# A change to a kernel

A Trainium2 kernel in raw Bass. Each change is traced through the code before it is run; then its result is given, and at the end why.

## The inputs

From the reference program:

~~~python
D_MODEL = 1024
BATCH = 1
SEQ = 512
DEPTH = 1
DEC_BATCH = 1
DEC_SEQ = 32
PAST_LEN = 1024
CHUNK = 64
Q_BLOCK = 128
EPS = 1e-6
ROPE_THETA = 10000.0
A_WIDTH = D_MODEL // 2
A_HD = 64
A_HEADS = A_WIDTH // A_HD
A_KV = 2
IDX_HEADS = 4
IDX_DIM = 64
INDEX_TOPK = 256
B_WIDTH = D_MODEL - A_WIDTH
B_HEADS = 4
B_DV = B_WIDTH // B_HEADS
B_DK = B_DV // 2
GATE_RANK = 16
GATE_TAU = 16.0
N_EXPERTS = 32
TOP_K = 4
D_FF = D_MODEL
SWIGLU_LIMIT = 7.0
SWIGLU_ALPHA = 1.702
MOE_BLOCK = 128
IN_WIDTHS = (A_HEADS * A_HD, A_KV * A_HD, A_KV * A_HD, IDX_HEADS * IDX_DIM, IDX_DIM, IDX_HEADS,
             B_HEADS * B_DK, B_HEADS * B_DK, B_HEADS * B_DV, GATE_RANK, B_WIDTH)
D_IN = sum(IN_WIDTHS)
kernel_name = 'hybrid_dsa_gla_moe_stream_step'
_drawn_inputs = setup_inputs
def setup_inputs(seed: int = 0) -> dict:
    key = jax.random.key(seed)
    ks = jax.random.split(key, 32)
    def nrm(k, shape, scale):
        return jax.random.normal(k, shape, jnp.float32) * scale
    d_mix = A_WIDTH + B_WIDTH
    return {
        'x_prompt': nrm(ks[0], (BATCH, SEQ, D_MODEL), 1.0),
        'x_sample': nrm(ks[1], (DEC_BATCH, DEC_SEQ, D_MODEL), 1.0),
        'cache_k': nrm(ks[2], (DEPTH, DEC_BATCH, PAST_LEN, A_KV, A_HD), 1.0),
        'cache_v': nrm(ks[3], (DEPTH, DEC_BATCH, PAST_LEN, A_KV, A_HD), 1.0),
        'cache_kidx': nrm(ks[4], (DEPTH, DEC_BATCH, PAST_LEN, IDX_DIM), 1.0),
        'state_gla': nrm(ks[5], (DEPTH, DEC_BATCH, B_HEADS, B_DK, B_DV), 0.3),
        'c_prompt': nrm(ks[6], (BATCH, D_MODEL), 1.0),
        'c_sample': nrm(ks[7], (DEC_BATCH, D_MODEL), 1.0),
        'w_mod': nrm(ks[8], (DEPTH, D_MODEL, 6 * D_MODEL), 0.5 * D_MODEL ** -0.5),
        'b_mod': nrm(ks[9], (DEPTH, 6 * D_MODEL), 0.02),
        'g_mix': 1.0 + nrm(ks[10], (DEPTH, D_MODEL), 0.02),
        'g_ffn': 1.0 + nrm(ks[11], (DEPTH, D_MODEL), 0.02),
        'w_in': nrm(ks[12], (DEPTH, D_MODEL, D_IN), D_MODEL ** -0.5),
        'gla_w_gate': nrm(ks[13], (DEPTH, GATE_RANK, B_HEADS * B_DK), GATE_RANK ** -0.5),
        'gla_b_gate': nrm(ks[14], (DEPTH, B_HEADS * B_DK), 0.1),
        'gla_g_out': 1.0 + nrm(ks[15], (DEPTH, B_DV), 0.02),
        'w_out': nrm(ks[16], (DEPTH, d_mix, D_MODEL), d_mix ** -0.5),
        'w_router': nrm(ks[17], (DEPTH, D_MODEL, N_EXPERTS), D_MODEL ** -0.5),
        'b_router': nrm(ks[18], (DEPTH, N_EXPERTS), 0.01),
        'w_gate_up': nrm(ks[19], (DEPTH, N_EXPERTS, D_MODEL, 2 * D_FF), D_MODEL ** -0.5),
        'b_gate_up': nrm(ks[20], (DEPTH, N_EXPERTS, 2 * D_FF), 0.01),
        'w_down': nrm(ks[21], (DEPTH, N_EXPERTS, D_FF, D_MODEL), D_FF ** -0.5),
        'b_down': nrm(ks[22], (DEPTH, N_EXPERTS, D_MODEL), 0.01),
        'w_mod_final': nrm(ks[23], (D_MODEL, 2 * D_MODEL), 0.5 * D_MODEL ** -0.5),
        'b_mod_final': nrm(ks[24], (2 * D_MODEL,), 0.02),
        'g_final': 1.0 + nrm(ks[25], (D_MODEL,), 0.02),
    }
def setup_inputs(seed=0):
    import zlib
    import numpy as np
    out = dict(_drawn_inputs(seed))
    spreads = {}
    factors = {'state_gla': 3.443,
     'g_ffn': 3.746,
     'gla_g_out': 8.0,
     'b_router': 6.035,
     'b_gate_up': 8.0,
     'b_down': 64.0,
     'g_final': 8.437,
     'b_mod_final': 2.897}
    for name, (base, spread) in spreads.items():
        noise = np.random.default_rng([zlib.crc32(name.encode()), seed]).standard_normal(out[name].shape)
        drawn = base * np.exp(spread * noise) if base else spread * noise
        out[name] = __import__('jax').numpy.asarray(drawn.astype(out[name].dtype))
    for name, factor in factors.items():
        out[name] = (out[name] * factor).astype(out[name].dtype)
    return out
~~~

## The kernel

This version passes the check below. Parts that the changes do not touch are left out, as marked.

~~~python
from contextlib import ExitStack
import concourse.bass as bass
from concourse import mybir
F32 = mybir.dt.float32
I32 = mybir.dt.int32
U32 = mybir.dt.uint32
ALU = mybir.AluOpType
ACT = mybir.ActivationFunctionType
AX = mybir.AxisListType
P = 128
D = 1024
KD = D // P
SEQ, DEC, PAST = 512, 32, 1024
NTOK = SEQ + DEC
T = 5
ROWS = [P, P, P, P, DEC]
TOK = [0, 128, 256, 384, 512]
SAMPLE = 4
HD = 64
NH, NIH, NBH, DV = 8, 4, 4, 128
NKEYS = [128, 256, 384, 512, PAST + DEC]
TOPK_PROMPT, TOPK_SAMPLE = min(256, SEQ // 4), min(256, (PAST + DEC) // 4)
CHUNK = 64
NE, TOPE = 32, 4
GT = 32
WIDE, NARROW, LARGEST = 22, 9, 22
GROUPS = [3] * WIDE + [4] + [2] * NARROW
FIRST = [sum(GROUPS[:b]) for b in range(NE + 1)]
GMAX = max(GROUPS)
NB = FIRST[NE]
NOV = 57
NG = NB + NOV
TABW = NG + GMAX
NO_ROW = (1 << 20) - 1
BLOCKS = NTOK // GT
AHEAD = 2
EPS = 1e-6
NEG = -3.0e38
MASKED = -1.0e30
CW = 512
SLOT = KD * CW
FRONT_RING = 3
GUC, DNC = 4, 2
QUARTERS, QW = 4, D // 4
LIMIT, ALPHA = 7.0, 1.702
QA, KA, VA, QI, KI, WI, QG, KG, VG, LR, RG = 0, 512, 640, 768, 1024, 1088, 1092, 1348, 1604, 2116, 2132
ORDER = [SAMPLE, 0, 1, 2, 3]
PAIRS = NH // 2
UNITS = [(SAMPLE, 0), (SAMPLE, 1)] + [(t, h) for t in range(4) for h in range(PAIRS)]
LAST = [PAIRS - 1] * 4 + [1]
NORM_VAR = ("pv", 2, 1)
NORM_USE = [("pv", 2, 2), ("pv", 2, 3), ("pv", 3, 0), ("pv", 3, 1), ("pv", 3, 2)]
UNIT = {x: u for u, x in enumerate(UNITS)}
SEG = NKEYS[SAMPLE] // 4
EARLY_MODS, MODS = 4, 16
def front_chunks():
    c = [("mod", n) for n in range(EARLY_MODS)]
    c += [(x, 0) for x in ("qi", "kv", "qa", "qkg", "vg", "rg")]
    c += [("mod", n) for n in range(EARLY_MODS, MODS)]
    return c + [("out", 0), ("out", 1)]
def top_k_plan():
    plan = {}
    def after(step, *atoms):
        plan.setdefault(step, []).extend(atoms)
# ... lines 65 to 125 left out
STEPS = steps()
TOP_K = top_k_plan()
JOB = {s: j for j, s in enumerate(STEPS)}
NJOBS = len(STEPS)
class Carver:
    def __init__(self, ap, words):
        self.ap, self.at, self.words = ap, 0, words
    def take(self, words):
        assert self.at + words <= self.words, (self.at, words, self.words)
        self.at += words
        return self.ap[:, self.at - words:self.at]
def build(nc, a, outs):
# ... lines 138 to 140 left out
    with ctx:
        def sem(name):
            return ctx.enter_context(nc.semaphore(name))
        def dram(name, shape, dt=F32):
            return nc.dram_tensor(name, shape, dt, kind="Internal").ap()
# ... lines 146 to 150 left out
        RAW, KEEP, WORK = 3 * SLOT, 1340, 27176
        keep_t = ctx.enter_context(nc.sbuf_tensor("keep", [P, KEEP], F32))
        AREA = RAW + FRONT_RING * SLOT + WORK
        with ExitStack() as front:
            raw_ring = front.enter_context(nc.sbuf_tensor("raw_ring", [P, RAW], F32))
            ring = front.enter_context(nc.sbuf_tensor("front_ring", [P, FRONT_RING * SLOT], F32))
            work_t = front.enter_context(nc.sbuf_tensor("work", [P, WORK], F32))
        with ExitStack() as experts:
            EX_WORDS, EX_TABLES = 9344, 9048
            assert (2 * GUC + DNC) * SLOT + EX_WORDS <= AREA
            gu0_t = experts.enter_context(nc.sbuf_tensor("gu_even", [P, GUC * SLOT], F32))
            dn_t = experts.enter_context(nc.sbuf_tensor("down_w", [P, DNC * SLOT], F32))
            gu1_t = experts.enter_context(nc.sbuf_tensor("gu_odd", [P, GUC * SLOT], F32))
            ex_t = experts.enter_context(nc.sbuf_tensor("expert_work", [P, EX_WORDS], F32))
        EARLY_AT = (GUC + DNC) * SLOT
        FIN_WORDS = EARLY_AT + GUC * SLOT
        with nc.sbuf_tensor("final_work", [P, FIN_WORDS], F32) as fin_t:
            pass
        psum = ctx.enter_context(nc.psum_tensor("psum", [P, 8, 512], F32))
        def wslot(n):
            return ring[:, n * SLOT:(n + 1) * SLOT].rearrange("p (k n) -> p k n", k=KD)
        def gu_slot(par, c):
            return (gu0_t, gu1_t)[par][:, c * SLOT:(c + 1) * SLOT].rearrange("p (k n) -> p k n", k=2)
        def dn_slot(c):
            return dn_t[:, c * SLOT:(c + 1) * SLOT].rearrange("p (k n) -> p k n", k=4)
        keep = Carver(keep_t, KEEP)
        ident = keep.take(P)
        before = keep.take(P)
# ... lines 179 to 192 left out
        by_place = keep.take(NE).bitcast(I32)
# ... lines 194 to 229 left out
        STAGE = 9280
# ... lines 231 to 291 left out
        first_of, limit_of, place_of, tie = op.take(NE), op.take(NE), op.take(NE), op.take(NE)
# ... lines 293 to 332 left out
        loaded = [sem(f"loaded{n}") for n in range(FRONT_RING)]
        gu_in = [[sem(f"gu_in{par}{c}") for c in range(GUC)] for par in range(2)]
        dn_in = [sem(f"dn_in{c}") for c in range(DNC)]
        gu_ready, gu_done = sem("gu_ready"), sem("gu_done")
        dn_ready, dn_done = sem("dn_ready"), sem("dn_done")
        consts = sem("consts")
        c_in, x_in, cache_in, tabs_in = sem("c_in"), sem("x_in"), sem("cache_in"), sem("tabs_in")
# ... lines 340 to 369 left out
        gathered, xgT_ready = sem("gathered"), sem("xgT_ready")
# ... lines 371 to 382 left out
        FIN_DMAS = 7 + T
# ... lines 384 to 387 left out
        def note(eng, s):
            eng.sem_inc(s, 1)
        ROWS_S_DMAS, ROW_DMAS, ROUTER_DMAS, ROW_MODS = 4, 4, 2, 10
        BIAS_DMAS = 2
        class Order:
            def __init__(self, eng, s):
                self.eng, self.s, self.n = eng, s, 0
            def __call__(self, ins):
                self.n = self.n + 1
                ins.then_inc(self.s, 1)
                self.eng.wait_ge(self.s, self.n)
        def bank(j, b=0):
            return psum[:, 2 * (j % 4) + b, :]
        def group(j):
            return psum[:, 2 * (j % 4):2 * (j % 4) + 2, :].rearrange("p b n -> p (b n)")
        def down_sum(g_):
            return psum[:, GMAX + g_, 0:QW]
        SPAN = {"qi": 81, "kv": 64, "qa": P, "vg": P, "rg": P, "y": P}
        def halves(ap):
            return ap.rearrange("p (b n) -> p b n", b=2)
        def turned(j):
            return psum[:, 2 * (j % 4):2 * (j % 4) + 2, 0:NTOK // 2]
        def filled(eng, j):
            eng.wait_ge(psum_filled, j + 1)
        def in_sbuf(eng, step):
            j = JOB[step]
            eng.wait_ge(psum_drained[j % 4], j // 4 + 1)
        def free_group(eng, j):
            if j >= 4:
                eng.wait_ge(psum_drained[j % 4], j // 4)
        chunks = front_chunks()
        CH = {c: n for n, c in enumerate(chunks)}
        NCH = len(chunks)
# ... lines 421 to 435 left out
        def chunk_in(eng, c):
            eng.wait_ge(loaded[CH[c] % FRONT_RING], need[CH[c]])
# ... lines 438 to 444 left out
        def x_rows(t):
            return x_s if t == SAMPLE else x_p[TOK[t]:TOK[t] + P, :]
# ... lines 447 to 461 left out
        def _(sp):
            sp.dma_start(bias64[0:48, :], a["b_mod"][0].rearrange("(m n) -> m n", n=P)).then_inc(bias_rows_in, 16)
            sp.dma_start(bias64[48:64, :], a["b_mod_final"].rearrange("(m n) -> m n", n=P)).then_inc(bias_rows_in, 16)
            for n, c in enumerate(chunks):
# ... lines 466 to 469 left out
                for at_, w, src in chunk_cols(c):
                    sp.dma_start(wslot(s)[:, :, at_:at_ + w], src).then_inc(loaded[s], 16)
                if c == ("mod", 3):
                    sp.dma_start(ckidx, a["cache_kidx"][0, 0].rearrange("(t p) n -> p t n", p=P)).then_inc(kidx_in, 16)
# ... lines 474 to 481 left out
            def load_gu(par, c, e):
                src = w_gu[bass.ds(e, 1), :, 2 * c:2 * c + 2, :].rearrange("e p k n -> p (e k) n")
                sp.dma_start(gu_slot(par, c), src).then_inc(gu_in[par][c], 16)
            def load_dn(c, e):
                src = w_dn[bass.ds(e, 1), :, 4 * c:4 * c + 4, :].rearrange("e p k n -> p (e k) n")
                sp.dma_start(dn_slot(c), src).then_inc(dn_in[c], 16)
            def bias_rows(e):
                at_ = slice(0, P, GT)
                sp.dma_start(brow[at_, 0:2 * QW].rearrange("u (t n) -> u t n", t=2),
                             a["b_gate_up"][0][bass.ds(e, 1), :].rearrange("e (t u n) -> (e u) t n", t=2, u=QUARTERS)).then_inc(bias_in, 16)
                sp.dma_start(brow[at_, 2 * QW:3 * QW],
                             a["b_down"][0][bass.ds(e, 1), :].rearrange("e (u n) -> (e u) n", u=QUARTERS)).then_inc(bias_in, 16)
            def next_bias(b, e):
                sp.wait_ge(bias_ready, b + 1)
                bias_rows(e)
            def next_gu(b, par, e):
                for c in range(GUC):
                    sp.wait_ge(gu_done, b * GUC + c + 1)
                    load_gu(par, c, e)
            def next_dn(b, e):
                for c in range(DNC):
                    sp.wait_ge(dn_done, b * DNC + c + 1)
                    load_dn(c, e)
            for t in range(T):
# ... lines 506 to 539 left out
            bias_rows(0)
            in_sbuf(sp, ("over",))
            def at_place(b):
                return sp.value_load(by_place[0:1, bass.ds(b, 1)], min_val=0, max_val=NE - 1)
            with sp.Fori(0, NE // 2 - 1) as p_:
                for par in range(2):
                    e = at_place(p_ * 2 + par + 1)
                    next_bias(p_ * 2 + par, e)
                    next_gu(p_ * 2 + par, par, at_place(p_ * 2 + par + 2))
                    next_dn(p_ * 2 + par, e)
            e = at_place(NE - 1)
            next_bias(NE - 2, e)
            next_dn(NE - 2, e)
            n_over = sp.value_load(over[0:1, NOV:NOV + 1], min_val=0, max_val=NOV)
            first = sp.value_load(over[0:1, 0:1], min_val=0, max_val=NE - 1)
            next_bias(NE - 1, first)
            with sp.If(n_over > 0):
                next_gu(NE - 2, 0, first)
                next_dn(NE - 1, first)
                next_bias(NE, sp.value_load(over[0:1, 1:2], min_val=0, max_val=NE - 1))
                with sp.If(n_over > 1):
# ... lines 561 to 571 left out
            for t in range(T):
                R = ROWS[t]
# ... lines 574 to 581 left out
        def _(act_e):
            order = Order(act_e, act_s)
            sc = nc.scalar
            def leave(dst, j, t, lo_, n, fn=ACT.Copy):
                if t != SAMPLE:
                    return sc.activation(dst, bank(j)[0:ROWS[t], lo_:lo_ + n], fn)
                w = SPAN[STEPS[j][0]]
                for q in range(4):
                    x, y = max(lo_, q * w), min(lo_ + n, (q + 1) * w)
                    if x < y:
                        ins = sc.activation(dst[:, x - lo_:y - lo_], bank(j)[32 * q:32 * q + DEC, x - q * w:y - q * w], fn)
                return ins
# ... lines 594 to 608 left out
            for j, s in enumerate(STEPS):
# ... lines 610 to 612 left out
                R = ROWS[t] if t < T else 0
# ... lines 614 to 780 left out
                if s == NORM_VAR:
                    act_e.wait_ge(o_var, 1)
                    sc.activation(rr4, vv4, ACT.Sqrt).then_inc(o_sqrt, 1)
            def gate_sigmoid(n):
                act_e.wait_ge(gate_added, n + 1)
                sc.activation(es, gu_s[:, 0:QW], ACT.Sigmoid, scale=ALPHA).then_inc(gate_sig, 1)
            act_e.wait_ge(routed, 1)
            order(sc.activation(table_pull, ones[:, 0:1], ACT.Sigmoid))
            act_e.wait_ge(gates_made, 1)
            for i, t in enumerate(ORDER):
                act_e.dma_start(gates_dram[TOK[t]:TOK[t] + ROWS[t], :],
                                gates[0:ROWS[t], TOPE * i:TOPE * (i + 1)]).then_inc(gates_stored, 16)
            with act_e.Fori(0, WIDE) as b:
                for g_ in range(3):
                    gate_sigmoid(b * 3 + g_)
            for g_ in range(4):
                gate_sigmoid(FIRST[LARGEST] + g_)
            with act_e.Fori(0, NARROW) as b:
                for g_ in range(2):
                    gate_sigmoid(b * 2 + (FIRST[LARGEST + 1] + g_))
            act_e.wait_ge(gu_done, NE * GUC)
            act_e.wait_ge(gates_stored, 16 * T)
            act_e.dma_start(gate_rows[0:BLOCKS, :], gates_dram.rearrange("(b t) k -> b (t k)", t=GT)).then_inc(gate_rows_in, 16)
# ... lines 804 to 811 left out
            with act_e.If(n_over > 0):
                with act_e.Fori(0, n_over) as j:
                    gate_sigmoid(j + NB)
            act_e.wait_ge(ys_stored[1], 16 * sum(GROUPS[1::2]))
            act_e.wait_ge(ys_stored[0], n_over * 16 + 16 * sum(GROUPS[0::2]))
            act_e.wait_ge(gathered, (n_over + (NB + AHEAD)) * 16)
            act_e.wait_ge(bias_in, (n_over + NE + 1) * (BIAS_DMAS * 16))
            act_e.wait_ge(bias_ready, n_over + NE + 1)
            act_e.wait_ge(dn_done, (n_over + NE) * DNC)
            note(act_e, experts_done)
            for t in range(T):
# ... lines 823 to 828 left out
        def _(dve):
            order = Order(dve, dve_s)
            v = nc.vector
            def inv_sqrt(out, root, var, n, rows, spare=r2):
                o, r, x = out[0:rows, n], root[0:rows, n], var[0:rows, n]
                order(v.reciprocal(o, r))
                tmp = spare[0:rows, 0:o.shape[1]]
                order(v.tensor_tensor(tmp, o, o, ALU.mult))
                order(v.tensor_tensor(tmp, tmp, x, ALU.mult))
                order(v.tensor_scalar(tmp, tmp, -0.5, 1.5, ALU.mult, ALU.add))
                order(v.tensor_tensor(o, o, tmp, ALU.mult))
# ... lines 840 to 843 left out
            def x_scaled():
                dve.wait_ge(x_sq, 1)
                v.tensor_scalar(vv[:, 0:T], ss[:, 0:T], 1.0 / D, EPS, ALU.mult, ALU.add).then_inc(x_var, 1)
                dve.wait_ge(x_sqrt, 1)
                inv_sqrt(r3, rr, vv, slice(0, T), P)
                for t in range(T):
                    v.tensor_scalar(xs5[0:ROWS[t], t, :], xs5[0:ROWS[t], t, :], r3[0:ROWS[t], t:t + 1], None,
                                    ALU.mult).then_inc(x_norm, 1)
# ... lines 852 to 901 left out
            def rope(R, t, H, src, dst, tmp):
                x = src.rearrange("p (h d) -> p h d", h=H)
                o = dst.rearrange("p (h d) -> p h d", h=H)
                m = tmp.rearrange("p (h d) -> p h d", h=H)
                order(v.tensor_tensor(o, x, cs[0:R, t, 0:64].unsqueeze(1).to_broadcast([R, H, 64]), ALU.mult))
                for a_, b_ in ((0, 32), (32, 0)):
                    order(v.tensor_tensor(m[:, :, a_:a_ + 32], x[:, :, b_:b_ + 32],
                                          cs[0:R, t, 64 + a_:96 + a_].unsqueeze(1).to_broadcast([R, H, 32]), ALU.mult))
                return v.tensor_tensor(o, o, m, ALU.add)
            def gla_norm(s):
# ... lines 912 to 914 left out
                if s in NORM_USE:
# ... lines 916 to 920 left out
                    R = ROWS[t]
# ... lines 922 to 930 left out
            def dve_step(j, s):
# ... lines 932 to 935 left out
                R = ROWS[t] if t < T else 0
# ... lines 937 to 985 left out
                elif kind == "z":
                    filled(dve, j)
                    Z, B = gT2[:, 0:NTOK], bT[:, t, :]
# ... lines 989 to 1204 left out
                    def each(x):
                        return x.unsqueeze(1).to_broadcast([P, T, NE])
# ... lines 1207 to 1254 left out
            def turn_tokens(n_end, groups, par):
                dve.wait_ge(gathered, n_end * 16)
                dve.sem_inc(turn_settled, 1)
                v.transpose(xgT[par][:, 0:groups].rearrange("p g k n -> p (g k) n"),
                            xg[:, 0:groups * QW].rearrange("p (g f k) -> p g k f", g=groups, k=KD)).then_inc(xgT_ready, 1)
# ... lines 1260 to 1276 left out
            def rows_out(n, g_, par):
                v.tensor_tensor(ysb[par][g_], down_sum(g_), bias_b[:, 2 * QW:3 * QW], ALU.add).then_inc(ys_ready, 1)
            def spread_bias(b, rows_before):
                dve.wait_ge(ys_ready, rows_before + 1)
                dve.wait_ge(bias_in, (b + 1) * (BIAS_DMAS * 16))
                dve.sem_inc(bias_here, 1)
                v.stream_shuffle(bias_b, brow, [0] * 32).then_inc(bias_ready, 1)
            def expert_dve(b, par, n, before_, rows_kept, groups, groups_next):
                dve.wait_ge(bias_ready, b + 1)
                for g_ in range(groups):
                    if g_ < groups - 1:
                        dve.wait_ge(gu_ready, before_ + g_ + 1)
                    else:
                        dve.wait_ge(gu_done, (b + 1) * GUC)
                    gated(n + g_, g_)
                turn_tokens(n + (groups + groups_next), groups_next, 1 - par)
                if rows_kept is not None:
                    dve.wait_ge(ys_stored[par], rows_kept * 16)
                for g_ in range(groups):
                    if g_ < groups - 1:
                        dve.wait_ge(dn_ready, before_ + g_ + 1)
                    else:
                        dve.wait_ge(dn_done, (b + 1) * DNC)
                    rows_out(n + g_, g_, par)
                spread_bias(b + 1, n + groups)
# ... lines 1302 to 1309 left out
            order(v.tensor_tensor(gates.rearrange("p (t n) -> p t n", t=T), e4.rearrange("p (t n) -> p t n", t=T),
                                  gs1.unsqueeze(2).to_broadcast([P, T, TOPE]), ALU.mult))
            note(dve, gates_made)
            for b in range(2):
                expert_dve(b, b, FIRST[b], FIRST[b] - b, None, 3, 3)
            with dve.Fori(0, WIDE // 2 - 2) as p_:
                for par in range(2):
                    b = 2 + par
                    expert_dve(p_ * 2 + b, par, p_ * 6 + FIRST[b], p_ * 4 + (FIRST[b] - b), p_ * 3 + 3, 3, 3)
            b = WIDE - 2
            expert_dve(b, 0, FIRST[b], FIRST[b] - b, 3 * (b // 2), 3, 3)
            expert_dve(b + 1, 1, FIRST[b + 1], FIRST[b + 1] - b - 1, 3 * (b // 2), 3, 4)
            b = LARGEST
            kept = [sum(GROUPS[0:b:2]), sum(GROUPS[1:b:2])]
            expert_dve(b, 0, FIRST[b], FIRST[b] - b, kept[0], 4, 2)
            expert_dve(b + 1, 1, FIRST[b + 1], FIRST[b + 1] - b - 1, kept[1], 2, 2)
            b = LARGEST + 2
            kept = [sum(GROUPS[0:b:2]), sum(GROUPS[1:b:2])]
            with dve.Fori(0, NARROW // 2) as p_:
                for par in range(2):
                    expert_dve(p_ * 2 + (b + par), par, p_ * 4 + FIRST[b + par], p_ * 2 + (FIRST[b + par] - b - par),
                               p_ * 2 + kept[par], 2, 2)
            in_sbuf(dve, ("over",))
            n_over = dve.value_load(over[0:1, NOV:NOV + 1], min_val=0, max_val=NOV)
            with dve.If(n_over > 0):
                with dve.Fori(0, n_over) as jj:
                    dve.wait_ge(bias_ready, jj + NE + 1)
                    dve.wait_ge(gu_done, (jj + NE + 1) * GUC)
                    gated(jj + NB, 0)
                    dve.wait_ge(gathered, jj * 16 + (NB + AHEAD + 1) * 16)
                    dve.sem_inc(turn_settled, 1)
                    v.transpose(xgT[0][:, 0], xg[:, 0:QW].rearrange("p (f k) -> p k f", k=KD)).then_inc(xgT_ready, 1)
                    dve.wait_ge(ys_stored[0], jj * 16 + 16 * sum(GROUPS[0::2]))
                    dve.wait_ge(dn_done, (jj + NE + 1) * DNC)
                    rows_out(jj + NB, 0, 0)
                    spread_bias(jj + NE + 1, jj + (NB + 1))
# ... lines 1346 to 1353 left out
            def combine(t):
                R = ROWS[t]
                row = fS if t == SAMPLE else fP
                x2, o = xf[t][0:R, :], fo[t][0:R, :]
                dve.wait_ge(f_sum, t + 1)
                order(v.tensor_tensor(o, group(t)[0:R, :], row[0][0:R, :], ALU.mult))
                v.tensor_tensor(x2, x2, o, ALU.add).then_inc(f_made, 1)
            def last_norm(t):
                R = ROWS[t]
# ... lines 1363 to 1380 left out
        def _(pool):
# ... lines 1382 to 1406 left out
            def rope(R, t, H, src, dst):
                x = src.rearrange("p (h d) -> p h d", h=H)
                o = dst if len(dst.shape) == 3 else dst.rearrange("p (h d) -> p h d", h=H)
                m = rope_p[0:R, 0:H * 64].rearrange("p (h d) -> p h d", h=H)
                order(g.tensor_tensor(o, x, cs[0:R, t, 0:64].unsqueeze(1).to_broadcast([R, H, 64]), ALU.mult))
                for a_, b_ in ((0, 32), (32, 0)):
                    order(g.tensor_tensor(m[:, :, a_:a_ + 32], x[:, :, b_:b_ + 32],
                                          cs[0:R, t, 64 + a_:96 + a_].unsqueeze(1).to_broadcast([R, H, 32]), ALU.mult))
                return g.tensor_tensor(o, o, m, ALU.add)
            for j, s in enumerate(STEPS):
                kind = s[0]
                t = s[1] if len(s) > 1 else 0
                R = ROWS[t] if t < T else 0
# ... lines 1420 to 1461 left out
                elif kind == "catT" and t == ORDER[0]:
# ... lines 1463 to 1470 left out
                    order(g.iota(iota_g, pattern=[[1, NG]], base=0, channel_multiplier=0, allow_small_or_imprecise_dtypes=True))
                    order(g.iota(iota_r, pattern=[[1, GT]], base=0, channel_multiplier=0,
                                 allow_small_or_imprecise_dtypes=True))
                    for x, step in ((first_of, 3 * GT), (limit_of, 3 * GT), (place_of, 1)):
                        top = GT * GROUPS[LARGEST]
                        lo_, mid, hi_ = {3 * GT: (0, GT * FIRST[2], GT * FIRST[LARGEST + 1]), 1: (0, 2, LARGEST + 1)}[step]
                        if x is limit_of:
                            lo_, mid, hi_ = lo_ + 3 * GT, mid + 3 * GT, hi_ + 2 * GT
                        for at_, n, first, by in ((0, 2, lo_, step), (3, WIDE - 2, mid, step),
                                                  (LARGEST + 1, NARROW, hi_, 1 if x is place_of else 2 * GT)):
                            order(g.iota(x[:, at_:at_ + n], pattern=[[by, n]], base=first, channel_multiplier=0,
                                         allow_small_or_imprecise_dtypes=True))
                        order(g.memset(x[:, 2:3], float({0: GT * FIRST[LARGEST], 1: GT * FIRST[LARGEST] + top, 2: LARGEST}[
                            0 if x is first_of else 1 if x is limit_of else 2])))
                    order(g.iota(tie, pattern=[[-1, NE]], base=0, channel_multiplier=0, allow_small_or_imprecise_dtypes=True))
                    order(g.memset(tie[:, 0:1], 4.0 * GT * NTOK))
                    order(g.memset(tie[:, 1:2], 2.0 * GT * NTOK))
# ... lines 1488 to 1503 left out
            def settle():
                pool.sem_inc(pool_settled, 1)
            def gather(first, n, before_):
                g.tensor_copy(idx_now[:, 0:n], tab[:, bass.ds(first, n)]).then_inc(idx_copied, 1)
                pool.wait_ge(idx_copied, before_ + 1)
                settle()
                for g_ in range(n):
                    g.indirect_dma_start(xg[:, g_ * QW:(g_ + 1) * QW], None, h_quarters,
                                         bass.IndirectOffsetOnAxis(idx_now[:, g_:g_ + 1], 0),
                                         bounds_check=QUARTERS * NTOK - 1, oob_is_err=False).then_inc(gathered, 16)
            def store_rows(b, n, groups, par):
                pool.wait_ge(ys_ready, n + 2)
                g.tensor_copy(out_now[par][:, 0:groups], tab_out[:, bass.ds(n, groups)]).then_inc(out_copied, 1)
                pool.wait_ge(out_copied, b + 1)
                for g_ in range(groups):
                    if g_ > 0:
                        pool.wait_ge(ys_ready, n + (g_ + 2))
                    settle()
                    g.indirect_dma_start(ys_quarters, bass.IndirectOffsetOnAxis(out_now[par][:, g_:g_ + 1], 0), ysb[par][g_], None,
                                         bounds_check=QUARTERS * TOPE * NTOK - 1, oob_is_err=False).then_inc(ys_stored[par], 16)
            in_sbuf(pool, ("table",))
            pool.wait_ge(xg_clear, 1)
            gather(0, GROUPS[0], 0)
            def expert_pool(b, par, n, groups, groups_next):
                pool.wait_ge(xgT_ready, b + 1)
                settle()
                gather(n + groups, groups_next, b + 1)
                store_rows(b, n, groups, par)
            with pool.Fori(0, WIDE // 2 - 1) as p_:
                for par in range(2):
                    expert_pool(p_ * 2 + par, par, p_ * 6 + 3 * par, 3, 3)
            for b in range(WIDE - 2, LARGEST + 2):
                expert_pool(b, b % 2, FIRST[b], GROUPS[b], GROUPS[b + 1])
            with pool.Fori(0, NARROW // 2) as p_:
                for par in range(2):
                    b = LARGEST + 2 + par
                    expert_pool(p_ * 2 + b, par, p_ * 4 + FIRST[b], 2, 2)
            in_sbuf(pool, ("over",))
            n_over = pool.value_load(over[0:1, NOV:NOV + 1], min_val=0, max_val=NOV)
            with pool.If(n_over > 0):
                with pool.Fori(0, n_over) as jj:
                    pool.wait_ge(xgT_ready, jj + NE + 1)
                    settle()
                    gather(jj + (NB + 1), 1, jj + (NE + 1))
# ... lines 1548 to 1553 left out
        def _(pe):
            mm, tr = nc.tensor.matmul, nc.tensor.transpose
            def sample_product(j, b, xT, w):
                n = SPAN[STEPS[j][0]]
                for k in range(KD):
                    for q in range(4):
                        last = mm(bank(j, b)[32 * q:32 * q + DEC, 0:n], lhsT=xT[:, k, SEQ:NTOK], rhs=w[:, k, q * n:(q + 1) * n],
                                  start=(k == 0), stop=(k == KD - 1))
                return last
            def fill(dst, n):
                for _ in range(n):
                    mm(dst[:, 0:P], lhsT=ident, rhs=before, start=True, stop=True)
            pe.wait_ge(consts, 2)
            pe.wait_ge(c_silu, 1)
            for j, s in enumerate(STEPS):
                kind = s[0]
                t = s[1] if len(s) > 1 else 0
                R = ROWS[t] if t < T else 0
# ... lines 1572 to 1664 left out
                elif kind == "gs":
                    pe.wait_ge(gla_made, 8)
                    S = min(CHUNK, R)
# ... lines 1668 to 1678 left out
                elif kind == "gst":
                    in_sbuf(pe, ("kd", t))
                    S = min(CHUNK, R)
# ... lines 1682 to 1686 left out
                elif kind == "gi":
# ... lines 1688 to 1691 left out
                    S = min(CHUNK, R)
# ... lines 1693 to 1700 left out
                elif kind == "go":
                    in_sbuf(pe, ("gs", t))
                    S = min(CHUNK, R)
# ... lines 1704 to 1809 left out
            def gate_up(g_, par, c, xT):
                for k in (2 * c, 2 * c + 1):
                    w = gu_slot(par, c)[:, k % 2, :].rearrange("p (x n) -> p x n", x=2)
                    for u in range(QUARTERS):
                        last = mm(psum[GT * u:GT * u + GT, g_, :], lhsT=xT[:, g_, k, :], rhs=w[:, :, u * QW:(u + 1) * QW],
                                  start=(k == 0), stop=(k == KD - 1))
                return last
            def down(g_, c):
                for k in range(4 * c, 4 * c + 4):
                    for u in range(QUARTERS):
                        last = mm(down_sum(g_)[GT * u:GT * u + GT, :], lhsT=actT[g_][:, k, :],
                                  rhs=dn_slot(c)[:, k % 4, u * QW:(u + 1) * QW], start=(k == 0), stop=(k == KD - 1))
                return last
            def expert_pe(b, par, use_gu, n, groups):
                for c in range(GUC):
                    pe.wait_ge(gu_in[par][c], use_gu * 16 + 16)
                    for g_ in range(groups):
                        last = gate_up(g_, par, c, xgT[par])
                        if g_ == groups - 1:
                            last.then_inc(gu_done, 1)
                        elif c == GUC - 1:
                            last.then_inc(gu_ready, 1)
                for g_ in range(groups):
                    pe.wait_ge(actT_ready, n + g_ + 1)
                    if g_ == 0:
                        pe.wait_ge(ys_ready, n + 1)
                    for c in range(DNC):
                        if g_ == 0:
                            pe.wait_ge(dn_in[c], b * 16 + 16)
                        last = down(g_, c)
                        if g_ == groups - 1:
                            last.then_inc(dn_done, 1)
                    if g_ < groups - 1:
                        last.then_inc(dn_ready, 1)
            in_sbuf(pe, ("over",))
            in_sbuf(pe, ("rt", T - 1))
            fill(psum[:, 0, :], 28)
            with pe.Fori(0, WIDE // 2) as p_:
                for par in range(2):
                    pe.wait_ge(xgT_ready, p_ * 2 + par + 1)
                    expert_pe(p_ * 2 + par, par, p_, p_ * 6 + 3 * par, 3)
            for b in (LARGEST, LARGEST + 1):
                pe.wait_ge(xgT_ready, b + 1)
                expert_pe(b, b % 2, b // 2, FIRST[b], GROUPS[b])
            with pe.Fori(0, NARROW // 2) as p_:
                for par in range(2):
                    b = LARGEST + 2 + par
                    pe.wait_ge(xgT_ready, p_ * 2 + (b + 1))
                    expert_pe(p_ * 2 + b, par, p_ + b // 2, p_ * 4 + FIRST[b], 2)
            in_sbuf(pe, ("over",))
            n_over = pe.value_load(over[0:1, NOV:NOV + 1], min_val=0, max_val=NOV)
            with pe.If(n_over > 0):
                with pe.Fori(0, n_over) as jj:
                    pe.wait_ge(xgT_ready, jj + NE + 1)
                    expert_pe(jj + NE, 0, jj + NE // 2, jj + NB, 1)
            pe.wait_ge(gate_rows_in, 16)
            tr(bank(3)[:, 0:BLOCKS], gate_rows[0:BLOCKS, :], ident[0:BLOCKS, 0:BLOCKS]).then_inc(gate_turned, 1)
            fill(psum[:, 0, :], 45)
# ... lines 1868 to 1878 left out
INS = ["x_prompt", "x_sample", "cache_k", "cache_v", "cache_kidx", "state_gla", "c_prompt", "c_sample", "w_mod", "b_mod",
       "g_mix", "g_ffn", "w_in", "gla_w_gate", "gla_b_gate", "gla_g_out", "w_out", "w_router", "b_router", "w_gate_up",
       "b_gate_up", "w_down", "b_down", "w_mod_final", "b_mod_final", "g_final"]
OUTS = [(1, SEQ, D), (1, DEC, D), (1, 1, SEQ, 2, HD), (1, 1, SEQ, 2, HD), (1, 1, SEQ, HD), (1, 1, NBH, HD, DV),
        (1, 1, DEC, 2, HD), (1, 1, DEC, 2, HD), (1, 1, DEC, HD), (1, 1, NBH, HD, DV)]
def rope_table(np):
    half = HD // 2
    inv = (10000.0 ** (-np.arange(half, dtype=np.float64) / half)).astype(np.float32)
    pos = np.concatenate([np.arange(SEQ), PAST + np.arange(DEC)]).astype(np.float32)
    ang = (pos[:, None] * inv[None, :]).astype(np.float64)
    return np.concatenate([np.cos(ang), np.cos(ang), -np.sin(ang), np.sin(ang)], 1).astype(np.float32)
def kernel(**inputs):
# ... lines 1891 to 1898 left out
    for name, x in arrays.items():
        aps[name[3:]] = nc.dram_tensor(name, x.shape, mybir.dt.from_np(x.dtype), kind="ExternalInput").ap()
    outs = [nc.dram_tensor(f"out_{i}", shape, F32, kind="ExternalOutput").ap() for i, shape in enumerate(OUTS)]
# ... lines 1902 to 1905 left out
~~~

## The check

Each version is built for the chip and then run in the instruction-level simulator with its race detector on. The run must end, and the outputs must be finite and agree with the reference within bounds. A version can fail by a data race, a semaphore race, a deadlock, NaN or inf, wrong values, a read of memory that it has not written, or a refusal by the build. The simulator fills memory that was never written with NaN and refuses most reads of bytes that still belong to an earlier tile. The race detector takes semaphore waits and drains, with what follows from them, as order. Queue order serves between TensorE's matmuls and transposes, except in the row-tile case below; on another engine it does not order a compute instruction's write after an earlier compute instruction's read, whatever the distance. It also counts as data races, when nothing orders them, two engines on one PSUM bank and 32-partition quadrant, reads included; two matmuls from different row tiles of one tiling mode into one bank and quadrant; and two Pool instructions in which different Q7 cores both read or both write the same 16 partitions, the cores being counted from each operand's start partition. A wait on an engine's compute instruction covers its earlier compute instructions. Most reads of SBUF or PSUM bytes last written under another tensor's name are refused, padding included.

## Change 1, to the kernel above

~~~diff
--- before.py
+++ after.py
@@ -23,8 +23,9 @@
 CHUNK = 64
 NE, TOPE = 32, 4
 GT = 32
-WIDE, NARROW, LARGEST = 22, 9, 22
-GROUPS = [3] * WIDE + [4] + [2] * NARROW
+CYCLES, CYCLE = 6, [3, 3, 3, 2]
+GROUPS = [3] * 4 + CYCLE * CYCLES + [4] + [2] * 3
+LARGEST = GROUPS.index(4)
 FIRST = [sum(GROUPS[:b]) for b in range(NE + 1)]
 GMAX = max(GROUPS)
 NB = FIRST[NE]
@@ -171,8 +172,8 @@
             return ring[:, n * SLOT:(n + 1) * SLOT].rearrange("p (k n) -> p k n", k=KD)
         def gu_slot(par, c):
             return (gu0_t, gu1_t)[par][:, c * SLOT:(c + 1) * SLOT].rearrange("p (k n) -> p k n", k=2)
-        def dn_slot(c):
-            return dn_t[:, c * SLOT:(c + 1) * SLOT].rearrange("p (k n) -> p k n", k=4)
+        def dn_slot(c, home):
+            return home[:, c * SLOT:(c + 1) * SLOT].rearrange("p (k n) -> p k n", k=4)
         keep = Carver(keep_t, KEEP)
         ident = keep.take(P)
         before = keep.take(P)
@@ -482,9 +483,9 @@
             def load_gu(par, c, e):
                 src = w_gu[bass.ds(e, 1), :, 2 * c:2 * c + 2, :].rearrange("e p k n -> p (e k) n")
                 sp.dma_start(gu_slot(par, c), src).then_inc(gu_in[par][c], 16)
-            def load_dn(c, e):
+            def load_dn(c, e, home=dn_t):
                 src = w_dn[bass.ds(e, 1), :, 4 * c:4 * c + 4, :].rearrange("e p k n -> p (e k) n")
-                sp.dma_start(dn_slot(c), src).then_inc(dn_in[c], 16)
+                sp.dma_start(dn_slot(c, home), src).then_inc(dn_in[c], 16)
             def bias_rows(e):
                 at_ = slice(0, P, GT)
                 sp.dma_start(brow[at_, 0:2 * QW].rearrange("u (t n) -> u t n", t=2),
@@ -540,20 +541,22 @@
             bias_rows(0)
             in_sbuf(sp, ("over",))
             def at_place(b):
-                return sp.value_load(by_place[0:1, bass.ds(b, 1)], min_val=0, max_val=NE - 1)
-            with sp.Fori(0, NE // 2 - 1) as p_:
-                for par in range(2):
-                    e = at_place(p_ * 2 + par + 1)
-                    next_bias(p_ * 2 + par, e)
-                    next_gu(p_ * 2 + par, par, at_place(p_ * 2 + par + 2))
-                    next_dn(p_ * 2 + par, e)
+                return sp.value_load(by_place[0:1, b:b + 1], min_val=0, max_val=NE - 1)
+            for b in range(NE - 2):
+                e = at_place(b + 1)
+                next_bias(b, e)
+                next_gu(b, b % 2, at_place(b + 2))
+                next_dn(b, e)
             e = at_place(NE - 1)
             next_bias(NE - 2, e)
-            next_dn(NE - 2, e)
+            for c in range(DNC):
+                sp.wait_ge(gu_done, (NE - 2) * GUC + c + 1)
+                load_dn(c, e, gu0_t)
             n_over = sp.value_load(over[0:1, NOV:NOV + 1], min_val=0, max_val=NOV)
             first = sp.value_load(over[0:1, 0:1], min_val=0, max_val=NE - 1)
             next_bias(NE - 1, first)
             with sp.If(n_over > 0):
+                sp.wait_ge(dn_done, NE * DNC)
                 next_gu(NE - 2, 0, first)
                 next_dn(NE - 1, first)
                 next_bias(NE, sp.value_load(over[0:1, 1:2], min_val=0, max_val=NE - 1))
@@ -790,14 +793,8 @@
             for i, t in enumerate(ORDER):
                 act_e.dma_start(gates_dram[TOK[t]:TOK[t] + ROWS[t], :],
                                 gates[0:ROWS[t], TOPE * i:TOPE * (i + 1)]).then_inc(gates_stored, 16)
-            with act_e.Fori(0, WIDE) as b:
-                for g_ in range(3):
-                    gate_sigmoid(b * 3 + g_)
-            for g_ in range(4):
-                gate_sigmoid(FIRST[LARGEST] + g_)
-            with act_e.Fori(0, NARROW) as b:
-                for g_ in range(2):
-                    gate_sigmoid(b * 2 + (FIRST[LARGEST + 1] + g_))
+            for n in range(NB):
+                gate_sigmoid(n)
             act_e.wait_ge(gu_done, NE * GUC)
             act_e.wait_ge(gates_stored, 16 * T)
             act_e.dma_start(gate_rows[0:BLOCKS, :], gates_dram.rearrange("(b t) k -> b (t k)", t=GT)).then_inc(gate_rows_in, 16)
@@ -1310,25 +1307,9 @@
             order(v.tensor_tensor(gates.rearrange("p (t n) -> p t n", t=T), e4.rearrange("p (t n) -> p t n", t=T),
                                   gs1.unsqueeze(2).to_broadcast([P, T, TOPE]), ALU.mult))
             note(dve, gates_made)
-            for b in range(2):
-                expert_dve(b, b, FIRST[b], FIRST[b] - b, None, 3, 3)
-            with dve.Fori(0, WIDE // 2 - 2) as p_:
-                for par in range(2):
-                    b = 2 + par
-                    expert_dve(p_ * 2 + b, par, p_ * 6 + FIRST[b], p_ * 4 + (FIRST[b] - b), p_ * 3 + 3, 3, 3)
-            b = WIDE - 2
-            expert_dve(b, 0, FIRST[b], FIRST[b] - b, 3 * (b // 2), 3, 3)
-            expert_dve(b + 1, 1, FIRST[b + 1], FIRST[b + 1] - b - 1, 3 * (b // 2), 3, 4)
-            b = LARGEST
-            kept = [sum(GROUPS[0:b:2]), sum(GROUPS[1:b:2])]
-            expert_dve(b, 0, FIRST[b], FIRST[b] - b, kept[0], 4, 2)
-            expert_dve(b + 1, 1, FIRST[b + 1], FIRST[b + 1] - b - 1, kept[1], 2, 2)
-            b = LARGEST + 2
-            kept = [sum(GROUPS[0:b:2]), sum(GROUPS[1:b:2])]
-            with dve.Fori(0, NARROW // 2) as p_:
-                for par in range(2):
-                    expert_dve(p_ * 2 + (b + par), par, p_ * 4 + FIRST[b + par], p_ * 2 + (FIRST[b + par] - b - par),
-                               p_ * 2 + kept[par], 2, 2)
+            for b in range(NE):
+                kept = sum(GROUPS[b % 2:b:2])
+                expert_dve(b, b % 2, FIRST[b], FIRST[b] - b, kept if b > 1 else None, GROUPS[b], (GROUPS + [AHEAD])[b + 1])
             in_sbuf(dve, ("over",))
             n_over = dve.value_load(over[0:1, NOV:NOV + 1], min_val=0, max_val=NOV)
             with dve.If(n_over > 0):
@@ -1471,17 +1452,16 @@
                     order(g.iota(iota_g, pattern=[[1, NG]], base=0, channel_multiplier=0, allow_small_or_imprecise_dtypes=True))
                     order(g.iota(iota_r, pattern=[[1, GT]], base=0, channel_multiplier=0,
                                  allow_small_or_imprecise_dtypes=True))
-                    for x, step in ((first_of, 3 * GT), (limit_of, 3 * GT), (place_of, 1)):
-                        top = GT * GROUPS[LARGEST]
-                        lo_, mid, hi_ = {3 * GT: (0, GT * FIRST[2], GT * FIRST[LARGEST + 1]), 1: (0, 2, LARGEST + 1)}[step]
-                        if x is limit_of:
-                            lo_, mid, hi_ = lo_ + 3 * GT, mid + 3 * GT, hi_ + 2 * GT
-                        for at_, n, first, by in ((0, 2, lo_, step), (3, WIDE - 2, mid, step),
-                                                  (LARGEST + 1, NARROW, hi_, 1 if x is place_of else 2 * GT)):
-                            order(g.iota(x[:, at_:at_ + n], pattern=[[by, n]], base=first, channel_multiplier=0,
-                                         allow_small_or_imprecise_dtypes=True))
-                        order(g.memset(x[:, 2:3], float({0: GT * FIRST[LARGEST], 1: GT * FIRST[LARGEST] + top, 2: LARGEST}[
-                            0 if x is first_of else 1 if x is limit_of else 2])))
+                    for x, of, step in ((place_of, list(range(NE)), [1] * 5), (first_of, [GT * n for n in FIRST], [GT * n for n in GROUPS]),
+                                        (limit_of, [GT * (n + w) for n, w in zip(FIRST, GROUPS)], [GT * n for n in GROUPS])):
+                        wide, cycle, narrow = step[2], of[8] - of[4], of[NE - 1] - of[NE - 2]
+                        inner = x[:, 5:5 + 3 * CYCLES].rearrange("p (a b) -> p a b", b=3)
+                        for out, first, pattern in ((x[:, 0:2], of[0], [[wide, 2]]), (x[:, 3:5], of[2], [[wide, 2]]),
+                                                    (inner, of[4], [[cycle, CYCLES], [wide, 3]]),
+                                                    (x[:, 5 + 3 * CYCLES:5 + 4 * CYCLES], of[7], [[cycle, CYCLES]]),
+                                                    (x[:, NE - 3:NE], of[NE - 3], [[narrow, 3]])):
+                            order(g.iota(out, pattern=pattern, base=first, channel_multiplier=0, allow_small_or_imprecise_dtypes=True))
+                        order(g.memset(x[:, 2:3], float(of[LARGEST])))
                     order(g.iota(tie, pattern=[[-1, NE]], base=0, channel_multiplier=0, allow_small_or_imprecise_dtypes=True))
                     order(g.memset(tie[:, 0:1], 4.0 * GT * NTOK))
                     order(g.memset(tie[:, 1:2], 2.0 * GT * NTOK))
@@ -1529,15 +1509,8 @@
                 settle()
                 gather(n + groups, groups_next, b + 1)
                 store_rows(b, n, groups, par)
-            with pool.Fori(0, WIDE // 2 - 1) as p_:
-                for par in range(2):
-                    expert_pool(p_ * 2 + par, par, p_ * 6 + 3 * par, 3, 3)
-            for b in range(WIDE - 2, LARGEST + 2):
-                expert_pool(b, b % 2, FIRST[b], GROUPS[b], GROUPS[b + 1])
-            with pool.Fori(0, NARROW // 2) as p_:
-                for par in range(2):
-                    b = LARGEST + 2 + par
-                    expert_pool(p_ * 2 + b, par, p_ * 4 + FIRST[b], 2, 2)
+            for b in range(NE):
+                expert_pool(b, b % 2, FIRST[b], GROUPS[b], (GROUPS + [AHEAD])[b + 1])
             in_sbuf(pool, ("over",))
             n_over = pool.value_load(over[0:1, NOV:NOV + 1], min_val=0, max_val=NOV)
             with pool.If(n_over > 0):
@@ -1814,13 +1787,13 @@
                         last = mm(psum[GT * u:GT * u + GT, g_, :], lhsT=xT[:, g_, k, :], rhs=w[:, :, u * QW:(u + 1) * QW],
                                   start=(k == 0), stop=(k == KD - 1))
                 return last
-            def down(g_, c):
+            def down(g_, c, home):
                 for k in range(4 * c, 4 * c + 4):
                     for u in range(QUARTERS):
                         last = mm(down_sum(g_)[GT * u:GT * u + GT, :], lhsT=actT[g_][:, k, :],
-                                  rhs=dn_slot(c)[:, k % 4, u * QW:(u + 1) * QW], start=(k == 0), stop=(k == KD - 1))
+                                  rhs=dn_slot(c, home)[:, k % 4, u * QW:(u + 1) * QW], start=(k == 0), stop=(k == KD - 1))
                 return last
-            def expert_pe(b, par, use_gu, n, groups):
+            def expert_pe(b, par, use_gu, n, groups, dn_home=dn_t):
                 for c in range(GUC):
                     pe.wait_ge(gu_in[par][c], use_gu * 16 + 16)
                     for g_ in range(groups):
@@ -1836,7 +1809,7 @@
                     for c in range(DNC):
                         if g_ == 0:
                             pe.wait_ge(dn_in[c], b * 16 + 16)
-                        last = down(g_, c)
+                        last = down(g_, c, dn_home)
                         if g_ == groups - 1:
                             last.then_inc(dn_done, 1)
                     if g_ < groups - 1:
@@ -1844,18 +1817,9 @@
             in_sbuf(pe, ("over",))
             in_sbuf(pe, ("rt", T - 1))
             fill(psum[:, 0, :], 28)
-            with pe.Fori(0, WIDE // 2) as p_:
-                for par in range(2):
-                    pe.wait_ge(xgT_ready, p_ * 2 + par + 1)
-                    expert_pe(p_ * 2 + par, par, p_, p_ * 6 + 3 * par, 3)
-            for b in (LARGEST, LARGEST + 1):
+            for b in range(NE):
                 pe.wait_ge(xgT_ready, b + 1)
-                expert_pe(b, b % 2, b // 2, FIRST[b], GROUPS[b])
-            with pe.Fori(0, NARROW // 2) as p_:
-                for par in range(2):
-                    b = LARGEST + 2 + par
-                    pe.wait_ge(xgT_ready, p_ * 2 + (b + 1))
-                    expert_pe(p_ * 2 + b, par, p_ + b // 2, p_ * 4 + FIRST[b], 2)
+                expert_pe(b, b % 2, b // 2, FIRST[b], GROUPS[b], gu0_t if b == NE - 1 else dn_t)
             in_sbuf(pe, ("over",))
             n_over = pe.value_load(over[0:1, NOV:NOV + 1], min_val=0, max_val=NOV)
             with pe.If(n_over > 0):
~~~

### Trace

1. Hunks in order.
 - Constants: `GROUPS` becomes four 3s, six cycles of 3,3,3,2, one 4 and three 2s. `LARGEST` follows from it, and `WIDE` and `NARROW` go.
 - `dn_slot(c, home)` and `load_dn(c, e, home=dn_t)` take a tensor.
 - SP: the expert loop is unrolled. The last down weights go to `gu0_t` under `gu_done`, and the overflow branch gains a wait on `dn_done`.
 - ACT: sigmoids are unrolled over `NB`.
 - DVE: `expert_dve` is unrolled with a computed `kept`.
 - Pool: the iota tables for `first_of`, `limit_of` and `place_of` are rebuilt, and `expert_pool` is unrolled.
 - PE: `down` and `expert_pe` take a home, and the loop is unrolled.

2. Constants. The length is 4+24+1+3 = 32. The sum is 12+66+4+6 = 88, and the old sum was 66+4+18 = 88, so `NB`, `NG` and `TABW` keep their values. `LARGEST` = 28, `FIRST[28]` = 78, `FIRST[29]` = 82, `FIRST[31]` = 86. Any use of `WIDE` or `NARROW` in the left-out lines cannot be seen.

3. Iota tables. Do the 32 columns each get one place? Columns 0,1 take places 0,1; column 2 takes 28; columns 3,4 take 2,3. Columns 5 to 22 take 4+4a+b with b in 0..2, so 4,5,6,8,...,26. Columns 23 to 28 take 7,11,...,27, and columns 29 to 31 take 29,30,31. All 32 places appear once.
 For `first_of`, `cycle` = 32·(`FIRST[8]`−`FIRST[4]`) = 32·11 and `wide` = 96, so place 4 starts at row 384, 5 at 480, 8 at 736; `FIRST[8]`·32 = 23·32 = 736 agrees.
 For `limit_of`, place 7 ends at 32·(21+2) = 736 and steps by 352; place 30 minus 29 is 64. The 22 widths of 3 or more still sit at columns 0 to 22 except that column 2 has 4, as before, so capacity per column is unchanged. The patterns are two-dimensional at most and each output's shape matches. Nothing wrong here.

4. DVE. `kept` at b=2 is `GROUPS[0]` = 3, which is the old value. At b=9 it is `GROUPS[1:9:2]` = 3+3+3+2 = 11, the rows stored by odd places 1,3,5,7. At b=31 the next count is `AHEAD` = 2, so `turn_tokens` waits for 86+2+2 = 90 gathers, which is `NB + AHEAD`. The thresholds `FIRST[b] - b` count the increments of `gu_ready` and `dn_ready`, each given groups−1 times per expert. The sums agree.

5. PSUM on a 2-to-3 transition, new at places 7 to 8. Could `gate_up` reach bank 2 while DVE still reads it? Bank 2 was last used by place 6, and PE waited `actT_ready` for all of place 6's groups. Banks 4 to 7 are guarded by `ys_ready >= n + 1`, which covers every earlier `rows_out`. Both banks are free by then.

6. Pool. `gather(n + groups, groups_next, b + 1)` follows `xgT_ready >= b + 1`, and `idx_copied` counts one per gather. For b=31 the gather starts at column 88, inside `TABW`. `out_now[par]` is rewritten after `ys_ready >= n + 2`, and DVE's `rows_out` of place b is behind `ys_stored[par]` for `kept` rows, so the older scatter has finished reading. ACT issues 88 sigmoids in the order 0 to 87, the old order.

7. The new home as memory. Places 28 and 30 use `gu_even`. `next_gu(28, 0, ...)` loads place 30 there. The new load into slot c waits `gu_done >= 30*4 + c + 1`, that is 121 and 122. PE increments that on the last group's matmul of chunk c for place 30, after all its groups, so chunk c has been read. Place 31's gate-up uses `gu_odd`. PE reads the new weights through `gu0_t`, the same name that the DMA writes. The later `next_gu(NE - 2, 0, first)` comes after `sp.wait_ge(dn_done, NE * DNC)`, so place 31's down matmuls have finished. The bytes of `gu_even` are safe.

8. The semaphore of that load. `load_dn` still increments `dn_in[c]` whatever its home. Is the expert-30 load finished, and its wait passed, before the expert-31 load can increment? The totals are: the first load gives 16 and b=0..29 bring it to 31·16 = 496 for place 30; the new load brings 512. PE's waits are `pe.wait_ge(dn_in[c], b * 16 + 16)`, so 496 for place 30 and 512 for place 31.
 In the old code `next_dn(NE - 2, e)` waited `dn_done >= 61` and 62, which are increments of place 30's own down matmuls, after PE's wait at 496. That wait is now gone.
 The SP order is now: at b=29, `next_dn` waits `dn_done >= 59` and 60 and issues place 30's down load; then `next_bias(30, e)` waits `bias_ready >= 31`; then `gu_done >= 121` and the new load into `gu0_t`, incrementing `dn_in[0]`.

9. Can either remaining wait close this? `bias_ready` 31 comes from `spread_bias(30, ...)` at the end of `expert_dve(29)`, which needs place 29's rows and bias; it needs nothing of place 30's down load. `gu_done` 121 comes in `expert_pe(30)`, in the first loop, where PE waits only on `gu_in[par][c]`; the `dn_in` wait comes later in the second loop. So neither event follows the landing of place 30's weights or PE's wait at 496.
 With the count at 480, both loads can be in flight. Either one's 16 lifts it to 496, or a mix of single engine increments can. PE can then read `dn_t` while place 30's load is still writing it. The Trainium skill's DMA page states this hazard: two DMAs in flight on one semaphore may let a wait for the first pass on increments of the second, and completion is not first-in first-out per issuing engine. SP's issue order therefore does not rescue it. The same holds for c=1 with 122.

10. Remaining places. `dn_in` after that: `next_dn(NE - 1, first)` waits `dn_done` 63 and 64, behind PE's wait at 512, so it is ordered. The `gu_in[0]` total reaches 17·16 = 272 for the first overflow block, which matches `use_gu` = 16. The left-out lines of the overflow loop and of the early final loads cannot be judged; register use by the unrolled `value_load` calls is also not settled by the printed lines.

11. Weighing. Layout, group counts and table values hold. The fault that stands is the reuse of `dn_in[c]` for a load released by `gu_done` instead of `dn_done`: the wait at 496 can be met by increments of two unordered DMAs. The missing order exists on every run, since no chain covers it, while a stale read of `dn_t` is only possible and follows from it. The forecast is a report of a semaphore race on `dn_in`, with a build refusal or a data race on `dn_t` as lesser possibilities.

Verdict before the run: it fails with a semaphore race (chance of passing: 10 in 100).

### Result

The version failed with a semaphore race.

~~~text
SemaphoreRace: PE (I-16149) waits for semaphore $116 dn_in0 >= 496, which can be met by SP (I-2103) (incremented it to 496) and also by SP (I-2135) (incremented it to 512): on hardware the wait may pass after either.
~~~

## Trying a fix

Steps 8 and 9 found it: PE's wait for `dn_in0` >= 496 counts SP's load for place 30 (I-2103), while the load into `gu0_t` (I-2135) raises it to 512. SP must first wait for 496, which keeps the `gu_done` release and every total.

~~~diff
--- before.py
+++ after.py
@@ -552,4 +552,5 @@
             for c in range(DNC):
                 sp.wait_ge(gu_done, (NE - 2) * GUC + c + 1)
+                sp.wait_ge(dn_in[c], (NE - 1) * 16)
                 load_dn(c, e, gu0_t)
             n_over = sp.value_load(over[0:1, NOV:NOV + 1], min_val=0, max_val=NOV)
~~~

SP issues the second load only after the increments that PE's wait at 496 counts, so neither slot can mix two loads. Place 30's load was issued before and waits for nothing later, so no cycle arises. The totals 496, 512 and the first overflow load's 528 stay right, and that load still follows `dn_done`. The risk left is a fault hidden behind the first, likely in the left-out final loads over `gu_even` or in overflow code. Chance of passing: 80 in 100.

The patched version passed the check.

The run confirms that the added wait on `dn_in[c]` ends the reported race and that the totals 496 and 512 still fit; whether the run took the overflow branch, where the total is 528, is not printed. The patched version was not run on a chip. It cures the fault, but gives up the overlap of place 30's down load with the last one. "SP must first wait for 496" is too strong: a semaphore of its own for the last load, with the overflow waits recounted, would also do.

## Why change 1 failed

The rule that decides the case: an increment that a wait for at least a count did not count is safe when it is ordered after the wait, or after the increments that the wait counted. The Trainium skill's DMA page agrees that two DMAs in flight on one semaphore can pass a wait early. Before the change, `next_dn(NE - 2, e)` waited for `dn_done` 61 and 62, behind PE's wait. A chip could feed PE stale `dn_t` bytes; this was not run.

The trace in hindsight. Steps 8 and 9 decided it: the two totals on `dn_in`, and the finding that neither `bias_ready` 31 nor `gu_done` 121 follows PE's wait. Step 3 is false in "The 22 widths of 3 or more": there are 23, namely 22 threes and one four, in columns 0 to 22; its conclusion on capacity stands. The doubts in steps 2 and 10 about left-out uses of `WIDE` and `NARROW`, the left-out lines of the overflow loop and the unrolled `value_load` registers did not stop the patched version, which keeps those parts and passed. The stale `dn_t` read that the trace named follows from this race and goes with it.

To carry over. When a prefetch is released by an earlier event into a new buffer but keeps its old arrival semaphore, check whether the previous load's wait, or its landing, still precedes the new increment; a buffer that is free does not make the shared count safe.
